# Hybrid transformer layer: dilated and stick-breaking attention, memory cross-attention, gated convolutional feed-forward

A Trainium2 kernel in Tile, and a series of changes to it. Each change is traced through the code, then its result is given.

The kernel runs one layer over 1024 tokens of width 1024, and most products split each fp32 operand into a float32r high part and remainder and sum three partial products in PSUM (`mm3`, or `qk` with stacked halves). A Python loop over ten head pairs alternates attention units with the projections of the next pair: six pairs run the four-stage dilated pipeline of `dil_step`, four run `sb_unit`, and `combine` merges the dilated groups. The PSUM pool holds eight banks under the tags `tr` (2), `mm` (3), `zz` (2) and `av` (1), and SBUF tiles rotate through tagged slots in `ap`, `bp` and later `xp`. Intermediate results pass through the DRAM tiles `ga_d`, `yt_d`, `o_d` and `rs_d`. No semaphore is written by hand: the tile framework derives the waits between engines and DMA queues from the tiles that each instruction reads and writes.

## The inputs

The reference program's inputs, by name, type and shape:

~~~text
x: float32 [1, 1024, 1024]
mem: float32 [1, 256, 1024]
ln_mix_g: float32 [1, 1024]
w_in: float32 [1, 1024, 5888]
b_gate: float32 [1, 2048]
w_branch_a: float32 [1, 256, 1024]
w_branch_b: float32 [1, 512, 1024]
w_out: float32 [1, 1024, 1024]
ln_x_g: float32 [1, 1024]
ln_mem_g: float32 [1, 1024]
w_xq: float32 [1, 1024, 512]
w_xkv: float32 [1, 1024, 1024]
w_xo: float32 [1, 512, 1024]
ln_ffn_g: float32 [1, 1024]
w_up: float32 [1, 1024, 5632]
conv_w: float32 [1, 3, 5632]
conv_b: float32 [1, 5632]
w_down: float32 [1, 2816, 1024]
ln_f_g: float32 [1024]
~~~

## The kernel

This version passes the check below.

~~~python
from contextlib import ExitStack
import concourse.bass as bass
import concourse.tile as tile
from concourse import mybir
from concourse._compat import with_exitstack
F32 = mybir.dt.float32
F32R = mybir.dt.float32r
AF = mybir.ActivationFunctionType
ALU = mybir.AluOpType
PSUM = bass.MemoryType.PSUM
DRAM = bass.MemoryType.DRAM
P = 128
T = 1024
D = 1024
NK = D // P
HT = 512
MEM = 256
EPS = 1e-6
NEG = -1.0e30
DIL = (1, 4, 16)
NA = 6
NS = 4
DFF = 2816
NF = DFF // P
OW = 132
NST = 11
NOST = 5
CPOS = 8
GATES = (0, 0, 0, 0, 0, 0, 0, 1, 1)
TAIL_MIX = 4
V_MIX, V_X, V_MEM, V_FFN, V_BG, V_CB, V_CW, V_N = 0, 8, 16, 24, 32, 48, 92, 224
@with_exitstack
def hybrid_layer(ctx: ExitStack, tc: tile.TileContext, x, xT, mem, memT, w_in, w_br, w_out, w_xq, w_xk, w_xv, w_xo, w_up,
                 w_down, vecs, ln_f, consts, tabs, out):
    nc = tc.nc
    cp = ctx.enter_context(tc.tile_pool(name="cp", bufs=1))
    dp = ctx.enter_context(tc.tile_pool(name="dp", bufs=1, space=DRAM))
    bp = ctx.enter_context(tc.tile_pool(name="bp", bufs=1))
    pp = ctx.enter_context(tc.tile_pool(name="pp", bufs=1, space=PSUM))
    ident = cp.tile([P, P], F32, name="ident")
    vec = cp.tile([P, V_N], F32, name="vec")
    neghalf = cp.tile([P, 8], F32, name="neghalf")
    ga_d = dp.tile([16, P, T], F32, name="ga_d")
    yt_d = dp.tile([6, P, T], F32, name="yt_d")
    o_d = dp.tile([T, NA * OW], F32, name="o_d")
    rs_d = dp.tile([T], F32, name="rs_d")
    def f(ap):
        return ap.bitcast(F32)
    def raw_w(dram, n=1024):
        raw = bp.tile([P, n], F32, tag="wr", name="wr", bufs=3)
        nc.sync.dma_start(raw, dram)
        return raw
    def split(raw):
        n = raw.shape[1]
        hi = bp.tile([P, n], F32R, tag="wh", name="wh", bufs=4)
        lo = bp.tile([P, n], F32R, tag="wl", name="wl", bufs=4)
        nc.scalar.activation(hi, raw, AF.Copy)
        nc.vector.tensor_tensor(lo, raw, f(hi), op=ALU.subtract)
        return hi, lo
    def wchunks(dram, n=1024, raw=None):
        raw = raw_w(dram, n) if raw is None else raw
        for c in range(0, n, 512):
            yield (c // P, ) + split(raw[:, c:min(n, c + 512)])
    def act2():
        hi = bp.tile([P, NK, HT], F32R, tag="a2h", name="a2h", bufs=2)
        lo = bp.tile([P, NK, HT], F32R, tag="a2l", name="a2l", bufs=2)
        return hi, lo
    def mm3(ps, wl, rl, first, last):
        (wh, wo), (rh, ro) = wl, rl
        nc.tensor.matmul(ps, wh, rh, start=first, stop=False)
        nc.tensor.matmul(ps, wh, ro, start=False, stop=False)
        nc.tensor.matmul(ps, wo, rh, start=False, stop=last)
    def hilo(hi, lo, ps, scale=None):
        if scale is None:
            nc.scalar.activation(hi, ps, AF.Copy)
            nc.vector.tensor_tensor(lo, ps, f(hi), op=ALU.subtract)
        else:
            nc.scalar.activation(hi, ps, AF.Copy, scale=scale)
            nc.vector.scalar_tensor_tensor(lo, ps, scale, f(hi), op0=ALU.mult, op1=ALU.subtract)
    def rstd(ss, n=1):
        nc.gpsimd.tensor_tensor(ss, ss, neghalf[:, :n], op=ALU.pow)
    def transpose_gain(xns, dst, gain):
        n = len(xns)
        for k in range(NK):
            tp = pp.tile([P, 512], F32, tag="tr", name="trg", bufs=2)
            for i, xn in enumerate(xns):
                nc.tensor.transpose(tp[:, i * P:(i + 1) * P], xn[:, k * P:(k + 1) * P], ident)
            hi, lo = dst(k)
            hilo(hi, lo, tp[:, :n * P], vec[:, gain + k:gain + k + 1])
    def row_bcast(cols, n):
        tp = pp.tile([P, 512], F32, tag="tr", name="trr", bufs=2)
        for i in range(n):
            nc.tensor.transpose(tp[:, i * P:(i + 1) * P], cols[:, i:i + 1].to_broadcast([P, P]), ident)
        return tp
    sa = ExitStack()
    ap = sa.enter_context(tc.tile_pool(name="ap", bufs=1, side="right"))
    nc.vector.memset(neghalf, -0.5)
    cst = ap.tile([P, 512], F32, name="cst")
    band = cst[:, 0:256]
    bdiag = cst[:, 256:384]
    strict = cst[:, 384:512]
    nT = [act2(), act2()]
    J0 = (0, 6, 12)
    nc.sync.dma_start(vec, vecs)
    raw0 = [raw_w(w_in[J0[0]])]
    ws0 = []
    for k in range(NK):
        xt = ap.tile([P, T], F32, tag="xs", name="xt", bufs=4)
        nc.sync.dma_start(xt, xT[k])
        if k < 2:
            raw0.append(raw_w(w_in[J0[k + 1]]))
        for h in range(2):
            hilo(nT[h][0][:, k], nT[h][1][:, k], xt[:, h * HT:(h + 1) * HT], vec[:, V_MIX + k:V_MIX + k + 1])
    nc.sync.dma_start(ident, consts[:, 0:P])
    nc.sync.dma_start(cst, consts[:, P:])
    rs8 = ap.tile([P, 8], F32, name="rs8")
    for t in range(8):
        xk = ap.tile([P, D], F32, tag="kg", name="xk", bufs=4)
        nc.sync.dma_start(xk, x[t * P:(t + 1) * P, :])
        nc.scalar.activation(xk, xk, AF.Square, accum_out=rs8[:, t:t + 1])
    nc.vector.tensor_scalar(rs8, rs8, 1.0 / D, EPS, op0=ALU.mult, op1=ALU.add)
    rstd(rs8, 8)
    rbc = ap.tile([P, T], F32, name="rbc")
    for q in range(2):
        nc.vector.tensor_copy(rbc[:, q * HT:(q + 1) * HT], row_bcast(rs8[:, 4 * q:4 * q + 4], 4))
    zsc = ap.tile([P, 2, 8], F32, name="zsc")
    nc.vector.tensor_scalar(zsc[:, 0], rs8, 0.125, None, op0=ALU.mult)
    nc.vector.tensor_scalar(zsc[:, 1], rs8, -0.125, None, op0=ALU.mult)
    nc.gpsimd.dma_start(rs_d.rearrange("(t p) -> p t", p=P), rs8)
    rs_perm = {1: rs8}
    def load_rs_perm():
        rs_perm[4] = ap.tile([P, 8], F32, name="rs_p1")
        rs_perm[16] = ap.tile([P, 8], F32, name="rs_p2")
        for r in range(4):
            nc.sync.dma_start(rs_perm[4][:, 2 * r:2 * r + 2], rs_d.rearrange("(c p r) -> r p c", c=2, r=4)[r])
        for e in range(2):
            nc.sync.dma_start(rs_perm[16][e * 64:(e + 1) * 64], rs_d.rearrange("(l b e) -> e l b", b=8, e=2)[e])
    def project(j):
        ps = [pp.tile([P, HT], F32, tag="mm", name="mm", bufs=3) for _ in range(2)]
        for k0, wh, wl in wchunks(w_in[j]):
            for h in range(2):
                for kk in range(4):
                    k, ks = k0 + kk, slice(kk * P, (kk + 1) * P)
                    mm3(ps[h], (wh[:, ks], wl[:, ks]), (nT[h][0][:, k], nT[h][1][:, k]), k == 0, k == NK - 1)
        return ps
    def project_first():
        bank = lambda tag, bufs: pp.tile([P, HT], F32, tag=tag, name="mm0", bufs=bufs)
        ps = [[bank("mm", 3), bank("mm", 3)], [bank("mm", 3), bank("av", 1)], [bank("zz", 2), bank("zz", 2)]]
        for c in range(2):
            ws = [split(raw0[j][:, c * 512:(c + 1) * 512]) for j in range(3)]
            for kk in range(4):
                k, ks = 4 * c + kk, slice(kk * P, (kk + 1) * P)
                for j in range(3):
                    for h in range(2):
                        mm3(ps[j][h], (ws[j][0][:, ks], ws[j][1][:, ks]), (nT[h][0][:, k], nT[h][1][:, k]), k == 0,
                            k == NK - 1)
        return dict(zip(J0, ps))
    ready = project_first()
    def projected(j):
        return ready.pop(j) if j in ready else project(j)
    def evac_rstd(j):
        ps = projected(j)
        xs = ap.tile([P, T], F32, tag="xs", name="xr", bufs=4)
        for h in range(2):
            hs = slice(h * HT, (h + 1) * HT)
            nc.vector.tensor_tensor(xs[:, hs], ps[h], rbc[:, hs], op=ALU.mult)
        return xs
    def gate(j):
        nc.gpsimd.dma_start(ga_d[j], evac_rstd(30 + j))
    def evac_perm(j, dil):
        ps = projected(j)
        xs = ap.tile([P, T], F32, tag="xs", name="xs", bufs=4)
        n = HT // dil
        for h in range(2):
            if dil == 1:
                nc.scalar.activation(xs[:, h * HT:(h + 1) * HT], ps[h], AF.Copy)
            else:
                nc.scalar.activation(xs.rearrange("p (r l) -> p r l", r=dil)[:, :, h * n:(h + 1) * n],
                                     ps[h].rearrange("p (l r) -> p r l", r=dil), AF.Copy)
        return xs
    def q_stacks(src):
        qa = ap.tile([P, T], F32R, tag="st", name="qa", bufs=NST)
        qb = ap.tile([P, T], F32R, tag="st", name="qb", bufs=NST)
        nc.scalar.activation(qa[0:64], src[0:64], AF.Copy)
        nc.scalar.activation(qb[64:128], src[64:128], AF.Copy)
        nc.vector.tensor_tensor(qa[64:128], src[0:64], f(qa[0:64]), op=ALU.subtract)
        nc.vector.tensor_tensor(qb[0:64], src[64:128], f(qb[64:128]), op=ALU.subtract)
        return qa, qb
    def k_stacks(src):
        kl = ap.tile([P, T], F32R, tag="st", name="kl", bufs=NST)
        kh = []
        for r in (0, 64):
            t = ap.tile([P, T], F32R, tag="st", name="kh", bufs=NST)
            a, b = slice(r, r + 64), slice(64 - r, 128 - r)
            nc.scalar.activation(t[a], src[a], AF.Copy)
            nc.vector.tensor_tensor(kl[a], src[a], f(t[a]), op=ALU.subtract)
            nc.gpsimd.dma_start(t[b], t[a])
            kh.append((t, kl, a))
        return kh
    def qk(z, q, k, i, c0, n):
        ql = q[:, i * P:(i + 1) * P]
        kh, kl, rows = k
        nc.tensor.matmul(z, ql, kh[:, c0:c0 + n], start=True, stop=False)
        nc.tensor.matmul(z, ql[rows], kl[rows, c0:c0 + n], start=False, stop=True)
    def v_tokens(xs, rs):
        v = ap.tile([P, 8, P], F32, tag="v", name="v", bufs=2)
        for q in range(2):
            tp = pp.tile([P, 512], F32, tag="tr", name="trv", bufs=2)
            for i in range(4):
                nc.tensor.transpose(tp[:, i * P:(i + 1) * P], xs[:, (4 * q + i) * P:(4 * q + i + 1) * P], ident)
            nc.vector.tensor_tensor(v[:, 4 * q:4 * q + 4, :], tp.rearrange("p (a b) -> p a b", a=4),
                                    rs[:, 4 * q:4 * q + 4].unsqueeze(2).to_broadcast([P, 4, P]), op=ALU.mult)
        return v
    tab = {}
    def rope(xs, g):
        if g not in tab:
            c = ap.tile([P, T], F32, tag="cos", name="cos")
            s = ap.tile([P, T], F32, tag="sin", name="sin")
            nc.sync.dma_start(c, tabs[g, 0])
            nc.sync.dma_start(s, tabs[g, 1])
            rp = rbc.rearrange("p (l r) -> p r l", r=DIL[g])
            for tb in (c, s):
                tv = tb.rearrange("p (r l) -> p r l", r=DIL[g])
                nc.vector.tensor_tensor(tv, tv, rp, op=ALU.mult)
            tab[g] = (c, s)
        c, s = tab[g]
        xw = ap.tile([P, T], F32, tag="xs", name="xw", bufs=4)
        for b in range(4):
            o = (b ^ 1) * 32
            nc.gpsimd.dma_start(xw[b * 32:(b + 1) * 32], xs[o:o + 32])
        nc.vector.tensor_tensor(xs, xs, c, op=ALU.mult)
        nc.gpsimd.tensor_tensor(xw, xw, s, op=ALU.mult)
        nc.vector.tensor_tensor(xs, xs, xw, op=ALU.add)
        return xs
    pairs = {}
    def proj_pair(p):
        st = pairs[p] = {}
        dil = DIL[p // 2] if p < NA else 1
        jq, jk, jv = (p, 6 + p, 12 + p) if p < NA else (18 + p - NA, 22 + p - NA, 26 + p - NA)
        def do_q():
            xs = evac_perm(jq, dil)
            if p < NA:
                rope(xs, p // 2)
            st["q"] = q_stacks(xs)
        def do_k():
            if p < NA:
                xs = evac_perm(jk, dil)
                rope(xs, p // 2)
            else:
                xs = evac_rstd(jk)
            st["k"] = k_stacks(xs)
        def do_v():
            st["v"] = v_tokens(evac_perm(jv, dil), rs_perm[dil])
        return [do_q, do_k, do_v]
    def dil_scores(us):
        st = pairs[us[0]["p"]]
        zs = [pp.tile([P, 2, 256], F32, tag="zz", name="zs", bufs=2) for _ in range(2)]
        for n_, u in enumerate(us):
            g, i = u["p"] // 2, u["i"]
            if g == 2:
                u["win"] = (i // 2) * 256, (i % 2) * P, P, bdiag, [i]
            elif i % (8 if g == 0 else 2) == 0:
                u["win"] = i * P, 0, P, band[:, 128:256], [i]
            else:
                u["win"] = (i - 1) * P, 0, 256, band, [i - 1, i]
            for a in range(2):
                qk(zs[a][:, n_], st["q"][a], st["k"][a], i, u["win"][0], 256)
        for n_, u in enumerate(us):
            _, c0, n, mask, u["blocks"] = u["win"]
            sp = u["sp"] = ap.tile([P, 2, 256], F32, tag="kg", name="sp", bufs=4)
            ost = u["ost"] = ap.tile([P, OW], F32, tag="ost", name="ost", bufs=NOST)
            nm = ap.tile([P, 2], F32, tag="nm", name="nm", bufs=3)
            for a in range(2):
                nc.vector.tensor_tensor_reduce(sp[:, a, :n], zs[a][:, n_, c0:c0 + n], mask, 1.0, NEG * 2,
                                               ALU.add, ALU.max, ost[:, 128 + a:129 + a])
            nc.vector.tensor_scalar(nm, ost[:, 128:130], -0.125, None, op0=ALU.mult)
            for a in range(2):
                nc.scalar.activation(sp[:, a, :n], sp[:, a, :n], AF.Exp, scale=0.125, bias=nm[:, a:a + 1],
                                     accum_out=ost[:, 130 + a:131 + a])
    def dil_turn(u):
        nb, sp = len(u["blocks"]), u["sp"]
        tp = pp.tile([P, 512], F32, tag="tr", name="trp", bufs=2)
        for a in range(2):
            for b in range(nb):
                o = (a * nb + b) * P
                nc.tensor.transpose(tp[:, o:o + P], sp[:, a, b * P:(b + 1) * P], ident)
        pt = u["pt"] = ap.tile([P, 512], F32, tag="at", name="pt", bufs=4)
        nc.scalar.activation(pt[:, :2 * nb * P], tp[:, :2 * nb * P], AF.Copy)
    def dil_read(u):
        nb, pt, v = len(u["blocks"]), u["pt"], pairs[u["p"]]["v"]
        av = pp.tile([P, 512], F32, tag="av", name="avd", bufs=1)
        for b in range(nb):
            for a in range(2):
                o = (a * nb + b) * P
                nc.tensor.matmul(av[a * 64:(a + 1) * 64, 0:P], v[:, u["blocks"][b], a * 64:(a + 1) * 64], pt[:, o:o + P],
                                 start=b == 0, stop=b == nb - 1)
        ot = u["ot"] = ap.tile([P, P], F32, tag="ot", name="ot", bufs=2)
        nc.scalar.activation(ot, av[:, 0:P], AF.Copy)
    def dil_store(u):
        p, i, ost = u["p"], u["i"], u["ost"]
        to = pp.tile([P, 512], F32, tag="tr", name="tro", bufs=2)
        nc.tensor.transpose(to[:, 0:P], u["ot"], ident)
        nc.vector.tensor_copy(ost[:, 0:128], to[:, 0:P])
        cols = slice(p * OW, (p + 1) * OW)
        if p < 2:
            nc.gpsimd.dma_start(o_d[i * P:(i + 1) * P, cols], ost)
        elif p < 4:
            r, b = i // 2, i % 2
            nc.gpsimd.dma_start(o_d.rearrange("(l r) c -> r l c", r=4)[r, b * P:(b + 1) * P, cols], ost)
        else:
            for e in range(2):
                nc.gpsimd.dma_start(o_d.rearrange("(l r) c -> r l c", r=16)[2 * i + e, :, cols],
                                    ost[e * 64:(e + 1) * 64])
    dil = [dict(p=n // 8, i=n % 8) for n in range(8 * NA)]
    def dil_step(n):
        if n % 2 == 0 and n < len(dil):
            dil_scores(dil[n:n + 2])
        for d, stage in enumerate((dil_turn, dil_read, dil_store)):
            if 0 <= n - d - 1 < len(dil):
                stage(dil[n - d - 1])
    def combine(t4):
        tps = [pp.tile([P, 512], F32, tag="tr", name="trc", bufs=2) for _ in range(2)]
        for q in range(4):
            t = t4 * 4 + q
            c = ap.tile([P, 3, 2, OW], F32, tag="kg", name="cmb", bufs=4)
            nc.gpsimd.dma_start(c.rearrange("p a b c -> p (a b c)"), o_d[t * P:(t + 1) * P, :])
            m = c[:, :, :, 128:130]
            l = c[:, :, :, 130:132]
            w = ap.tile([P, 8, 2, 2], F32, tag="cw", name="cw", bufs=2)
            mx = w[:, 3]
            nc.vector.tensor_tensor(mx, m[:, 0], m[:, 1], op=ALU.max)
            nc.vector.tensor_tensor(mx, mx, m[:, 2], op=ALU.max)
            e = w[:, 0:3]
            for g in range(3):
                nc.vector.tensor_tensor(e[:, g], m[:, g], mx, op=ALU.subtract)
            nc.scalar.activation(e.rearrange("p a b c -> p (a b c)"), e.rearrange("p a b c -> p (a b c)"), AF.Exp,
                                 scale=0.125)
            el = w[:, 4:7]
            for g in range(3):
                nc.vector.tensor_tensor(el[:, g], e[:, g], l[:, g], op=ALU.mult)
            nc.vector.tensor_tensor(el[:, 0], el[:, 0], el[:, 1], op=ALU.add)
            nc.vector.tensor_tensor(el[:, 0], el[:, 0], el[:, 2], op=ALU.add)
            nc.vector.reciprocal(w[:, 7], el[:, 0])
            y = ap.tile([P, 2, 2, 64], F32, tag="ost", name="ycmb", bufs=NOST)
            ys = ap.tile([P, 2, 2, 64], F32, tag="at", name="yscr", bufs=4)
            for g in range(3):
                nc.vector.tensor_tensor(e[:, g], e[:, g], w[:, 7], op=ALU.mult)
                dst = y if g == 0 else ys
                for b in range(2):
                    nc.vector.tensor_tensor(dst[:, b], c[:, g, b, 0:128].rearrange("p (h d) -> p h d", h=2),
                                            e[:, g, b].unsqueeze(2).to_broadcast([P, 2, 64]), op=ALU.mult)
                if g:
                    nc.vector.tensor_tensor(y, y, ys, op=ALU.add)
            for b in range(2):
                nc.tensor.transpose(tps[b][:, q * P:(q + 1) * P], y[:, b].rearrange("p h d -> p (h d)"), ident)
        for b in range(2):
            ye = ap.tile([P, 512], F32, tag="at", name="ye", bufs=4)
            nc.scalar.activation(ye, tps[b], AF.Copy)
            nc.gpsimd.dma_start(yt_d[b, :, t4 * HT:(t4 + 1) * HT], ye)
    av_cur = {}
    def sb_unit(p, i):
        st = pairs[p]
        L = P * (i + 1)
        if i % 4 == 0:
            av_cur[p] = pp.tile([P, 512], F32, tag="av", name="avs", bufs=1)
        av = av_cur[p]
        pieces = [(0, L)] if L <= 512 else ([(0, 384), (384, 640)] if L == 640 else [(0, 512), (512, L)])
        ats = []
        for a in range(2):
            kp = ap.tile([P, T], F32, tag="kg", name="kp", bufs=4)
            gg = ap.tile([P, T], F32, tag="kg", name="gg", bufs=4)
            for c0, c1 in pieces:
                z = pp.tile([P, 512], F32, tag="zz", name="zz", bufs=2)
                n = max(c1 - c0, 256)
                qk(z[:, :n], st["q"][a], st["k"][a], i, c0, n)
                n = c1 - c0
                if c1 == L:
                    nc.vector.tensor_tensor(z[:, n - P:n], z[:, n - P:n], strict, op=ALU.add)
                nc.scalar.activation(kp[:, c0:c1], z[:, :n], AF.Sigmoid, scale=zsc[:, 1, i:i + 1])
                nc.scalar.activation(gg[:, c0:c1], z[:, :n], AF.Sigmoid, scale=zsc[:, 0, i:i + 1])
            rev = kp[:, L - 1::-1] if L == T else kp[:, 0:L][:, ::-1]
            nc.vector.tensor_tensor_scan(rev, rev, rev, 1.0, op0=ALU.mult, op1=ALU.bypass)
            nc.vector.tensor_tensor(gg[:, 0:L - 1], gg[:, 0:L - 1], kp[:, 1:L], op=ALU.mult)
            at = []
            for b0 in range(0, i + 1, 4):
                nb = min(4, i + 1 - b0)
                tp = pp.tile([P, 512], F32, tag="tr", name="tra", bufs=2)
                for b in range(nb):
                    nc.tensor.transpose(tp[:, b * P:(b + 1) * P], gg[:, (b0 + b) * P:(b0 + b + 1) * P], ident)
                s = ap.tile([P, 512], F32, tag="at", name="at", bufs=4)
                nc.scalar.activation(s[:, :nb * P], tp[:, :nb * P], AF.Copy)
                at.append(s)
            ats.append(at)
        for b in range(i + 1):
            for a in range(2):
                nc.tensor.matmul(av[a * 64:(a + 1) * 64, (i % 4) * P:(i % 4 + 1) * P],
                                 st["v"][:, b, a * 64:(a + 1) * 64], ats[a][b // 4][:, (b % 4) * P:(b % 4 + 1) * P],
                                 start=b == 0, stop=b == i)
        if i % 4 == 3:
            ye = ap.tile([P, 512], F32, tag="at", name="ye", bufs=4)
            nc.vector.tensor_copy(ye, av)
            nc.gpsimd.dma_start(yt_d[2 + p - NA, :, (i // 4) * HT:(i // 4 + 1) * HT], ye)
    for fn in proj_pair(0):
        fn()
    load_rs_perm()
    gates = list(range(16))
    for p in range(NA + NS):
        units = [(dil_step, (8 * p + i,)) if p < NA else (sb_unit, (p, i)) for i in range(8)]
        if p == NA:
            units[CPOS:CPOS] = [(combine, (0,)), (combine, (1,))]
            units = [(dil_step, (8 * NA + i,)) for i in range(3)] + units
        gemms = [(fn, ()) for fn in proj_pair(p + 1)] if p + 1 < NA + NS else []
        ng = len(gates) if p == NA + NS - 1 else GATES[p]
        for _ in range(ng):
            gemms.append((gate, (gates.pop(0),)))
        nu, ngm = len(units), len(gemms)
        if p == NA + NS - 1:
            ngm = TAIL_MIX
        k = 0
        for u, (fn, a) in enumerate(units):
            while k < ngm and k * nu <= u * ngm:
                gemms[k][0](*gemms[k][1])
                k += 1
            fn(*a)
        while k < len(gemms):
            gemms[k][0](*gemms[k][1])
            k += 1
    def quad(name):
        return [pp.tile([P, HT], F32, tag="mm", name=name, bufs=3) for _ in range(3)] + [
            pp.tile([P, HT], F32, tag="av", name=name, bufs=1)]
    def tok_gemm(th, ch, nkg, wdram, lhs, done):
        ps = quad("mmt")
        for kg in range(nkg):
            ws = list(wchunks(wdram[ch, kg]))
            lh = [lhs(2 * kg + kk) for kk in range(2)]
            for t in range(4):
                ts_ = slice(t * P, (t + 1) * P)
                for kk in range(2):
                    lhi, llo = lh[kk]
                    mm3(ps[t], (lhi[:, ts_], llo[:, ts_]), ws[kk][1:], kg == 0 and kk == 0, kg == nkg - 1 and kk == 1)
        for t in range(4):
            done(4 * th + t, ch, ps[t])
    ssq = {}
    def residual(t, ch, ps):
        hs = h[t][:, ch * HT:(ch + 1) * HT]
        nc.vector.tensor_tensor(hs, ps, hs, op=ALU.add)
        if ch == 0:
            ssq[t] = bp.tile([P, 2], F32, tag="ss", name="ss", bufs=16)
        ss = ssq[t]
        nc.scalar.activation(ps, hs, AF.Square, accum_out=ss[:, ch:ch + 1])
        nc.vector.tensor_scalar(ss[:, ch:ch + 1], ss[:, ch:ch + 1], 1.0 / D, ss[:, 0:1] if ch else EPS, op0=ALU.mult,
                                op1=ALU.add)
        if ch:
            rstd(ss[:, 1:2])
    def norm_T(th, gain, scaled):
        hi, lo = act2()
        xns = []
        for t in range(4 * th, 4 * th + 4):
            rs = ssq[t][:, 1:2]
            if scaled:
                xn = xp.tile([P, D], F32, tag="xb", name="xn", bufs=NXB)
                nc.vector.tensor_scalar(xn, h[t], rs, None, op0=ALU.mult)
                xns.append(xn)
            else:
                xns.append(h[t])
                nc.vector.tensor_scalar(rs, rs, XS, None, op0=ALU.mult)
        transpose_gain(xns, lambda k: (hi[:, k], lo[:, k]), gain)
        return hi, lo
    yT = []
    for j in range(6):
        raw = raw_w(yt_d[j])
        hi = ap.tile([P, T], F32R, tag="st", name="yh", bufs=NST)
        lo = ap.tile([P, T], F32R, tag="st" if j else "v", name="yl", bufs=NST if j else 2)
        nc.scalar.activation(hi, raw, AF.Copy)
        nc.vector.tensor_tensor(lo, raw, f(hi), op=ALU.subtract)
        yT.append((hi, lo))
    merged = [act2(), act2()]
    for m in range(NK):
        gs = []
        for j in (m, 8 + m):
            g = ap.tile([P, T], F32, tag="kg", name="g", bufs=4)
            nc.sync.dma_start(g, ga_d[j])
            nc.scalar.activation(g, g, AF.Sigmoid, bias=vec[:, V_BG + j:V_BG + j + 1])
            gs.append(g)
        ws = []
        for _, wh, wl in wchunks(w_br[m], 768):
            ws += [(wh[:, c:c + P], wl[:, c:c + P]) for c in range(0, wh.shape[1], P)]
        for th in range(2):
            hs = slice(th * HT, (th + 1) * HT)
            pa = pp.tile([P, HT], F32, tag="mm", name="pa", bufs=3)
            pbr = pp.tile([P, HT], F32, tag="mm", name="pbr", bufs=3)
            for j in range(6):
                yh, yl = yT[j]
                mm3(pa if j < 2 else pbr, ws[j], (yh[:, hs], yl[:, hs]), j in (0, 2), j in (1, 5))
            ga, gb = gs[0][:, hs], gs[1][:, hs]
            nc.vector.tensor_tensor(ga, pa, ga, op=ALU.mult)
            nc.vector.tensor_tensor(gb, pbr, gb, op=ALU.mult)
            nc.vector.tensor_tensor(ga, ga, gb, op=ALU.add)
            hilo(merged[th][0][:, m], merged[th][1][:, m], ga)
    sa.close()
    hpool = ctx.enter_context(tc.tile_pool(name="hpool", bufs=1))
    h = []
    for t in range(8):
        ht = hpool.tile([P, D], F32, name=f"h{t}")
        nc.gpsimd.dma_start(ht, x[t * P:(t + 1) * P, :])
        h.append(ht)
    xp = ctx.enter_context(tc.tile_pool(name="xp", bufs=1, side="right"))
    XS = P ** -0.5
    NXB = 14
    NEARLY = 2
    carry = xp.tile([P, 2 * NF, 2], F32, name="carry")
    gF = xp.tile([P, D], F32, name="gF")
    nc.gpsimd.dma_start(gF, bass.AP(tensor=ln_f.tensor, offset=ln_f.offset, ap=[[0, P], [1, D]]))
    def slot(shape, dt, name):
        return xp.tile(shape, dt, tag="xb", name=name, bufs=NXB)
    KV = {}
    def mem_prep():
        KT = KV["k"] = (slot([P, 4, MEM], F32R, "kth"), slot([P, 4, MEM], F32R, "ktl"))
        VM = KV["v"] = (slot([P, 2, HT], F32R, "vmh"), slot([P, 2, HT], F32R, "vml"))
        mh = [slot([P, 4, MEM], F32R, "mh") for _ in range(2)]
        ml = [slot([P, 4, MEM], F32R, "ml") for _ in range(2)]
        for c in range(2):
            mr = slot([P, 4, MEM], F32, "mr")
            nc.gpsimd.dma_start(mr, memT[c])
            for kk in range(4):
                g = V_MEM + 4 * c + kk
                hilo(mh[c][:, kk], ml[c][:, kk], mr[:, kk], vec[:, g:g + 1])
        rsm = xp.tile([P, 2], F32, name="rsm")
        for t in range(2):
            mt = slot([P, D], F32, "mt")
            nc.gpsimd.dma_start(mt, mem[t * P:(t + 1) * P, :])
            nc.scalar.activation(mt, mt, AF.Square, accum_out=rsm[:, t:t + 1])
        nc.vector.tensor_scalar(rsm, rsm, 1.0 / D, EPS, op0=ALU.mult, op1=ALU.add)
        rstd(rsm, 2)
        rbm = slot([P, MEM], F32, "rbm")
        nc.vector.tensor_copy(rbm, row_bcast(rsm, 2)[:, :MEM])
        KV["m"] = mh, ml, rsm, rbm
    def mem_kv():
        KT, VM, (mh, ml, rsm, rbm) = KV["k"], KV["v"], KV["m"]
        for j in range(4):
            ps = pp.tile([P, MEM], F32, tag="mm", name="pk", bufs=3)
            for k0, wh, wl in wchunks(w_xk[j]):
                for kk in range(4):
                    k, ks = k0 + kk, slice(kk * P, (kk + 1) * P)
                    mm3(ps, (wh[:, ks], wl[:, ks]), (mh[k // 4][:, k % 4], ml[k // 4][:, k % 4]), k == 0, k == NK - 1)
            kf = slot([P, MEM], F32, "kf")
            nc.vector.tensor_tensor(kf, ps, rbm, op=ALU.mult)
            hilo(KT[0][:, j], KT[1][:, j], kf)
        ps = [pp.tile([P, HT], F32, tag="mm", name="pv", bufs=3) for _ in range(2)]
        for kg in range(4):
            for k0, wh, wl in wchunks(w_xv[kg]):
                k = 2 * kg + k0 // 4
                for t in range(2):
                    ts_ = slice(t * P, (t + 1) * P)
                    mm3(ps[t], (mh[k // 4][:, k % 4, ts_], ml[k // 4][:, k % 4, ts_]), (wh, wl), k == 0, k == NK - 1)
        for t in range(2):
            hilo(VM[0][:, t], VM[1][:, t], ps[t], rsm[:, t:t + 1])
    def w_out_half(th):
        hi, lo = merged[th]
        for ch in range(2):
            tok_gemm(th, ch, 4, w_out, lambda k: (hi[:, k], lo[:, k]), residual)
    def feat_gemm(ps, dram, n2):
        for k0, wh, wl in wchunks(dram):
            for kk in range(4):
                k, ks = k0 + kk, slice(kk * P, (kk + 1) * P)
                mm3(ps, (wh[:, ks], wl[:, ks]), (n2[0][:, k], n2[1][:, k]), k == 0, k == NK - 1)
    def pair_tile(name):
        t = slot([P, 2, HT], F32R, name)
        return t[:, 0], t[:, 1]
    def xq_half(n2):
        q = []
        for j in range(4):
            ps = pp.tile([P, HT], F32, tag="mm", name="pq", bufs=3)
            feat_gemm(ps, w_xq[j], n2)
            q.append(pair_tile("q"))
            hilo(*q[j], ps)
        return q
    def x_att(th, q):
        o, pts = [], {}
        KT, VM = KV["k"], KV["v"]
        def soft(hp, t):
            ts_ = slice(t * P, (t + 1) * P)
            z = pp.tile([P, 2, MEM], F32, tag="zz", name="zx", bufs=2)
            for e in range(2):
                hd = 2 * hp + e
                mm3(z[:, e], (q[hd][0][:, ts_], q[hd][1][:, ts_]), (KT[0][:, hd], KT[1][:, hd]), True, True)
            sc = ssq[4 * th + t][:, 1:2]
            sm = xp.tile([P, 3, 2], F32, tag="sm", name="sm", bufs=4)
            nc.vector.reduce_max(sm[:, 0], z, axis=mybir.AxisListType.X)
            nc.vector.tensor_scalar(sm[:, 0], sm[:, 0], sc, -1.0, op0=ALU.mult, op1=ALU.mult)
            if t % 2 == 0:
                pts[hp, t // 2] = slot([P, 2, 2, MEM], F32, "pr")
            pr = pts[hp, t // 2][:, t % 2]
            for e in range(2):
                nc.scalar.activation(pr[:, e], z[:, e], AF.Exp, scale=sc, bias=sm[:, 0, e:e + 1],
                                     accum_out=sm[:, 1, e:e + 1])
            nc.vector.reciprocal(sm[:, 2], sm[:, 1])
            for e in range(2):
                nc.vector.tensor_scalar(pr[:, e], pr[:, e], sm[:, 2, e:e + 1], None, op0=ALU.mult)
        def read(hp, e):
            hd = 2 * hp + e
            pl = []
            for mt in range(2):
                tp = pp.tile([P, 512], F32, tag="tr", name="trx", bufs=2)
                for t in range(4):
                    nc.tensor.transpose(tp[:, t * P:(t + 1) * P], pts[hp, t // 2][:, t % 2, e, mt * P:(mt + 1) * P], ident)
                pl.append(pair_tile("pt"))
                hilo(*pl[mt], tp)
            av = pp.tile([P, HT], F32, tag="zz", name="avx", bufs=2)
            for mt in range(2):
                vs = slice(hd * P, (hd + 1) * P)
                mm3(av, (VM[0][:, mt, vs], VM[1][:, mt, vs]), pl[mt], mt == 0, mt == 1)
            o.append(pair_tile("o"))
            hilo(*o[hd], av)
        for hp in range(2):
            for t in range(4):
                soft(hp, t)
            for e in range(2):
                read(hp, e)
        return o
    def xo_half(th, o):
        for ch in range(2):
            tok_gemm(th, ch, 2, w_xo, lambda k: o[k], residual)
    def up_pair(th, fp, acts):
        if fp < NEARLY:
            a2 = xp.tile([P, 2, HT], F32, tag="act", name="act", bufs=NEARLY)
        else:
            a2 = slot([P, 2, HT], F32, "act")
        for e in range(2):
            fi = 2 * fp + e
            ys = []
            for j in (fi, NF + fi):
                ps = pp.tile([P, HT], F32, tag="mm", name="pu", bufs=3)
                feat_gemm(ps, w_up[j], n3[th])
                u = xp.tile([P, HT + 2], F32, tag="u", name="u", bufs=2)
                y = xp.tile([P, HT], F32, tag="y", name="y", bufs=4)
                if th == 0:
                    nc.gpsimd.memset(u[:, 0:2], 0.0)
                else:
                    nc.gpsimd.tensor_copy(u[:, 0:2], carry[:, j])
                nc.scalar.activation(u[:, 2:], ps, AF.Copy)
                cw = V_CW + 3 * j
                nc.scalar.activation(y, ps, AF.Identity, scale=vec[:, cw + 2:cw + 3], bias=vec[:, V_CB + j:V_CB + j + 1])
                if th == 0:
                    nc.gpsimd.tensor_copy(carry[:, j], u[:, HT:HT + 2])
                nc.vector.scalar_tensor_tensor(y, u[:, 1:HT + 1], vec[:, cw + 1:cw + 2], y, op0=ALU.mult, op1=ALU.add)
                nc.vector.scalar_tensor_tensor(y, u[:, 0:HT], vec[:, cw:cw + 1], y, op0=ALU.mult, op1=ALU.add)
                ys.append(y)
            nc.scalar.activation(ys[0], ys[0], AF.Silu)
            nc.vector.tensor_tensor(a2[:, e], ys[0], ys[1], op=ALU.mult)
            acts.append(a2[:, e])
    def down_half(th, acts):
        fo = bp.tile([P, 4, D], F32, tag="a2h", name="fo", bufs=2)
        def lhs(k):
            hl = pair_tile("ahl")
            hilo(*hl, acts[k])
            return hl
        def final(t, ch, ps):
            residual(t, ch, ps)
            hs = slice(ch * HT, (ch + 1) * HT)
            ft = fo[:, t % 4]
            nc.vector.tensor_tensor(ft[:, hs], h[t][:, hs], gF[:, hs], op=ALU.mult)
            if ch:
                rs = ssq[t][:, 1:2]
                nc.vector.tensor_scalar(ft[:, 0:HT], ft[:, 0:HT], rs, None, op0=ALU.mult)
                nc.scalar.activation(ft[:, HT:], ft[:, HT:], AF.Copy, scale=rs)
                nc.sync.dma_start(out[t * P:(t + 1) * P, :], ft)
        for ch in range(2):
            tok_gemm(th, ch, NF // 2, w_down, lhs, final)
    NP_ = NF // 2
    mem_prep()
    w_out_half(0)
    n2 = [norm_T(0, V_X, False)]
    mem_kv()
    q0 = xq_half(n2[0])
    o0 = x_att(0, q0)
    w_out_half(1)
    n2.append(norm_T(1, V_X, False))
    xo_half(0, o0)
    n3 = [norm_T(0, V_FFN, True)]
    q1 = xq_half(n2[1])
    o1 = x_att(1, q1)
    acts = [[], []]
    for fp in range(NEARLY + 1):
        up_pair(0, fp, acts[0])
    xo_half(1, o1)
    n3.append(norm_T(1, V_FFN, True))
    for fp in range(NEARLY + 1, NP_):
        up_pair(0, fp, acts[0])
    down_half(0, acts[0])
    for fp in range(NP_):
        up_pair(1, fp, acts[1])
    down_half(1, acts[1])
def _tables():
    import numpy as np
    half = 32
    inv = (1.0 / (np.float32(10000.0) ** (np.arange(half, dtype=np.float32) * np.float32(2.0 / 64)))).astype(np.float32)
    ang = np.arange(T, dtype=np.float32)[:, None] * inv[None, :]
    cos, sin = np.cos(ang).astype(np.float32), np.sin(ang).astype(np.float32)
    c = np.concatenate([cos, cos, cos, cos], 1).T
    s = np.concatenate([-sin, sin, -sin, sin], 1).T
    tabs = np.stack([np.stack([a.reshape(P, T // d, d).transpose(0, 2, 1).reshape(P, T) for a in (c, s)]) for d in DIL])
    a = np.arange(P)[:, None]
    k = np.arange(256)[None, :]
    dist = a - k + P
    band = np.where((dist >= 0) & (dist <= P), 0.0, NEG)
    k = np.arange(P)[None, :]
    bd = np.where((a >= k) & (a // 64 == k // 64), 0.0, NEG)
    st = np.where(k < a, 0.0, NEG)
    consts = np.concatenate([np.eye(P), band, bd, st], 1).astype(np.float32)
    return np.ascontiguousarray(tabs.astype(np.float32)), np.ascontiguousarray(consts)
def _lay_out(i):
    import numpy as np
    a = {k: np.asarray(v) for k, v in i.items()}
    c = np.ascontiguousarray
    def feat(w, nk=None):
        k, n = w.shape
        return c(w.reshape(k // P, P, n // P, P).transpose(2, 1, 0, 3).reshape(n // P, P, k))
    def tok(w):
        k, n = w.shape
        return c(w.reshape(k // 256, 2, P, n // HT, HT).transpose(3, 0, 2, 1, 4).reshape(n // HT, k // 256, P, 1024))
    def col(v):
        return v.reshape(-1, P).T
    w_in = feat(a["w_in"][0])
    w_br = c(np.concatenate([feat(a["w_branch_a"][0]), feat(a["w_branch_b"][0])], 2))
    cw = a["conv_w"][0].reshape(3, 2 * NF, P).transpose(2, 1, 0).reshape(P, -1)
    vecs = c(np.concatenate([col(a["ln_mix_g"][0]), col(a["ln_x_g"][0]), col(a["ln_mem_g"][0]), col(a["ln_ffn_g"][0]),
                             col(a["b_gate"][0]), col(a["conv_b"][0]), cw], 1))
    tabs, consts = _tables()
    xkv = a["w_xkv"][0]
    return {
        "x": c(a["x"][0]), "xT": c(a["x"][0].T.reshape(NK, P, T)), "mem": c(a["mem"][0]),
        "memT": c(a["mem"][0].reshape(MEM, 2, 4, P).transpose(1, 3, 2, 0)), "w_in": w_in, "w_br": w_br, "w_out": tok(a["w_out"][0]),
        "w_xq": feat(a["w_xq"][0]), "w_xk": feat(xkv[:, :512]), "w_xv": tok(xkv[:, 512:])[0],
        "w_xo": tok(a["w_xo"][0]), "w_up": feat(a["w_up"][0]), "w_down": tok(a["w_down"][0]),
        "vecs": vecs, "ln_f": c(a["ln_f_g"]), "consts": consts, "tabs": tabs,
    }
def _program(arrays):
    import concourse.bacc as _bacc
    import concourse.tile as _tile
    from concourse import mybir as _mybir
    nc = _bacc.Bacc("TRN2", target_bir_lowering=False, num_devices=1)
    args = [nc.dram_tensor(f"in_{n}_dram", a.shape, _mybir.dt.from_np(a.dtype), kind="ExternalInput").ap()
            for n, a in arrays.items()]
    args.append(nc.dram_tensor("out_0_dram", (T, D), F32, kind="ExternalOutput").ap())
    with _tile.TileContext(nc, schedule_with_timeline_sim=True) as tc:
        hybrid_layer(tc, *args)
    return nc
def kernel(**inputs):
    from concourse.bass_utils import run_bass_kernel_spmd as _run
    arrays = _lay_out(inputs)
    nc = _program(arrays)
    r = _run(nc, [{f"in_{n}_dram": a for n, a in arrays.items()}], core_ids=[0])
    return r.results[0]["out_0_dram"].reshape(1, T, D)
~~~

## The check

Each version is built for the chip and then run in the instruction-level simulator with its race detector on. The run must end, and the outputs must be finite and agree with the reference within bounds. A version can fail by a data race (a PSUM bank conflict among them), a semaphore race, a deadlock, NaN or inf, wrong values, a read of memory that it has not written, or a refusal by the build. The simulator fills memory that was never written with NaN and refuses most reads of bytes that still belong to an earlier tile. Tile gives a tile its slot at its first write; tiles of one tag take their slots in the order in which the code first writes them, while other ready work may be reordered; a deadlock over slots is found when the kernel is built.

## Change 1, to the kernel above

~~~diff
--- before.py
+++ after.py
@@ -341,7 +341,7 @@
             nc.vector.tensor_tensor(el[:, 0], el[:, 0], el[:, 1], op=ALU.add)
             nc.vector.tensor_tensor(el[:, 0], el[:, 0], el[:, 2], op=ALU.add)
             nc.vector.reciprocal(w[:, 7], el[:, 0])
-            y = ap.tile([P, 2, 2, 64], F32, tag="ost", name="ycmb", bufs=NOST)
+            y = ap.tile([P, 2, 2, 64], F32, tag="ost", name="ycmb", bufs=3)
             ys = ap.tile([P, 2, 2, 64], F32, tag="at", name="yscr", bufs=4)
             for g in range(3):
                 nc.vector.tensor_tensor(e[:, g], e[:, g], w[:, 7], op=ALU.mult)
~~~

The tile `y` in `combine`, which shares the tag `ost` with the tiles of `dil_scores`, now asks for `bufs=3` instead of `bufs=NOST`. Two things are to be checked: whether the pool `ap` accepts and resolves two `bufs` values for the one tag `ost`, and whether the slots that tag ends up with cover every `ost` tile held from `dil_scores` to `dil_store`.

In pool `ap` the tag `ost` is first requested in `dil_scores` with `bufs=NOST`, and `NOST = 5`. The line `y = ap.tile([P, 2, 2, 64], F32, tag="ost", name="ycmb", bufs=3)` requests the same tag in the same pool with 3. Tiles of one tag share one set of `bufs` slots, sized to the largest of them, so a tag has a single count. The rest of the code keeps to this: the tile `yl` switches `bufs=NST if j else 2` exactly where its tag switches between `st` and `v`. The two requests for `ost` contradict each other.

In code order the pipeline holds up to five `ost` tiles. At an even step n, `dil_scores` takes tiles for units n and n+1 while n-3, n-2 and n-1 still wait for `dil_store`. That demand is never tested. Both requests are made while the kernel is traced, `dil_scores` from pass 0 and `combine` in pass 6, so the build stops at the `ycmb` request.

Verdict: the build refuses it.

Result: the version was refused by the build.

~~~text
AssertionError: In a pool, same tags must have the same bufs, align_bytes and offset, but bufs 3 != 5 or align_bytes 32 != 32 or offset None != None for ost
  line 752, in kernel: nc = _program(arrays)
  line 747, in _program: hybrid_layer(tc, *args)
  line 424, in hybrid_layer: fn(*a)
  line 344, in combine: y = ap.tile([P, 2, 2, 64], F32, tag="ost", name="ycmb", bufs=3)
~~~

## Change 2, to the kernel above

~~~diff
--- before.py
+++ after.py
@@ -132,9 +132,9 @@
         rs_perm[4] = ap.tile([P, 8], F32, name="rs_p1")
         rs_perm[16] = ap.tile([P, 8], F32, name="rs_p2")
         for r in range(4):
-            nc.sync.dma_start(rs_perm[4][:, 2 * r:2 * r + 2], rs_d.rearrange("(c p r) -> r p c", c=2, r=4)[r])
+            nc.gpsimd.dma_start(rs_perm[4][:, 2 * r:2 * r + 2], rs_d.rearrange("(c p r) -> r p c", c=2, r=4)[r])
         for e in range(2):
-            nc.sync.dma_start(rs_perm[16][e * 64:(e + 1) * 64], rs_d.rearrange("(l b e) -> e l b", b=8, e=2)[e])
+            nc.gpsimd.dma_start(rs_perm[16][e * 64:(e + 1) * 64], rs_d.rearrange("(l b e) -> e l b", b=8, e=2)[e])
     def project(j):
         ps = [pp.tile([P, HT], F32, tag="mm", name="mm", bufs=3) for _ in range(2)]
         for k0, wh, wl in wchunks(w_in[j]):
@@ -407,8 +407,7 @@
     for p in range(NA + NS):
         units = [(dil_step, (8 * p + i,)) if p < NA else (sb_unit, (p, i)) for i in range(8)]
         if p == NA:
-            units[CPOS:CPOS] = [(combine, (0,)), (combine, (1,))]
-            units = [(dil_step, (8 * NA + i,)) for i in range(3)] + units
+            units = [(dil_step, (8 * NA + i,)) for i in range(3)] + [(combine, (0,)), (combine, (1,))] + units
         gemms = [(fn, ()) for fn in proj_pair(p + 1)] if p + 1 < NA + NS else []
         ng = len(gates) if p == NA + NS - 1 else GATES[p]
         for _ in range(ng):
~~~

The loads of `rs_perm[4]` and `rs_perm[16]` move from the sync queue to the gpsimd queue, and the two `combine` units now run before the `sb_unit` calls of their pass instead of after them. Two things are to be checked: whether each permuted load reads `rs_d` after its write has landed, and whether every `dil_store` write to `o_d` precedes the `combine` read of it.

`rs_d` is a tile of the DRAM pool `dp`. Its writer is `nc.gpsimd.dma_start(rs_d.rearrange("(t p) -> p t", p=P), rs8)`, and the six loads now stand on the same queue. Sharing a queue does not make a write land before a later read. The order comes from the tracked read-after-write on `rs_d`, which makes each load wait for the write's completion. The loads are plain F32 copies, legal on gpsimd. Four cover columns 0 to 7 of `rs_perm[4]`, two cover partitions 0 to 127 of `rs_perm[16]`, and the first reader is `v_tokens` for pair 2.

In pass 6 the list is `dil_step` 48, 49, 50, then both `combine` units, then eight `sb_unit` calls. With `dil[n - d - 1]` and d = 2, those steps store units 45, 46 and 47, so all 48 stores precede `combine`. Each pair's eight units write 1024 rows of `o_d`, and the tracked dependency orders the reads. `combine` holds two `tr` tiles until each `ye` copy and takes no `av` tile, so no slot that `sb_unit` takes is held for a later reader.

Verdict: it passes the check.

Result: the version passed the check.

## Change 3, on top of change 2

~~~diff
--- before.py
+++ after.py
@@ -25,8 +25,7 @@
 OW = 132
 NST = 11
 NOST = 5
-CPOS = 8
-GATES = (0, 0, 0, 0, 0, 0, 0, 1, 1)
+GATES = (0, 0, 0, 0, 0, 0, 1, 1, 1)
 TAIL_MIX = 4
 V_MIX, V_X, V_MEM, V_FFN, V_BG, V_CB, V_CW, V_N = 0, 8, 16, 24, 32, 48, 92, 224
 @with_exitstack
@@ -127,14 +126,13 @@
     nc.vector.tensor_scalar(zsc[:, 0], rs8, 0.125, None, op0=ALU.mult)
     nc.vector.tensor_scalar(zsc[:, 1], rs8, -0.125, None, op0=ALU.mult)
     nc.gpsimd.dma_start(rs_d.rearrange("(t p) -> p t", p=P), rs8)
-    rs_perm = {1: rs8}
-    def load_rs_perm():
-        rs_perm[4] = ap.tile([P, 8], F32, name="rs_p1")
-        rs_perm[16] = ap.tile([P, 8], F32, name="rs_p2")
-        for r in range(4):
-            nc.gpsimd.dma_start(rs_perm[4][:, 2 * r:2 * r + 2], rs_d.rearrange("(c p r) -> r p c", c=2, r=4)[r])
-        for e in range(2):
-            nc.gpsimd.dma_start(rs_perm[16][e * 64:(e + 1) * 64], rs_d.rearrange("(l b e) -> e l b", b=8, e=2)[e])
+    rs_p1 = ap.tile([P, 8], F32, name="rs_p1")
+    rs_p2 = ap.tile([P, 8], F32, name="rs_p2")
+    for r in range(4):
+        nc.gpsimd.dma_start(rs_p1[:, 2 * r:2 * r + 2], rs_d.rearrange("(c p r) -> r p c", c=2, r=4)[r])
+    for e in range(2):
+        nc.gpsimd.dma_start(rs_p2[e * 64:(e + 1) * 64], rs_d.rearrange("(l b e) -> e l b", b=8, e=2)[e])
+    rs_perm = {1: rs8, 4: rs_p1, 16: rs_p2}
     def project(j):
         ps = [pp.tile([P, HT], F32, tag="mm", name="mm", bufs=3) for _ in range(2)]
         for k0, wh, wl in wchunks(w_in[j]):
@@ -252,31 +250,29 @@
         def do_v():
             st["v"] = v_tokens(evac_perm(jv, dil), rs_perm[dil])
         return [do_q, do_k, do_v]
-    def dil_scores(us):
-        st = pairs[us[0]["p"]]
-        zs = [pp.tile([P, 2, 256], F32, tag="zz", name="zs", bufs=2) for _ in range(2)]
-        for n_, u in enumerate(us):
-            g, i = u["p"] // 2, u["i"]
-            if g == 2:
-                u["win"] = (i // 2) * 256, (i % 2) * P, P, bdiag, [i]
-            elif i % (8 if g == 0 else 2) == 0:
-                u["win"] = i * P, 0, P, band[:, 128:256], [i]
-            else:
-                u["win"] = (i - 1) * P, 0, 256, band, [i - 1, i]
-            for a in range(2):
-                qk(zs[a][:, n_], st["q"][a], st["k"][a], i, u["win"][0], 256)
-        for n_, u in enumerate(us):
-            _, c0, n, mask, u["blocks"] = u["win"]
-            sp = u["sp"] = ap.tile([P, 2, 256], F32, tag="kg", name="sp", bufs=4)
-            ost = u["ost"] = ap.tile([P, OW], F32, tag="ost", name="ost", bufs=NOST)
-            nm = ap.tile([P, 2], F32, tag="nm", name="nm", bufs=3)
-            for a in range(2):
-                nc.vector.tensor_tensor_reduce(sp[:, a, :n], zs[a][:, n_, c0:c0 + n], mask, 1.0, NEG * 2,
-                                               ALU.add, ALU.max, ost[:, 128 + a:129 + a])
-            nc.vector.tensor_scalar(nm, ost[:, 128:130], -0.125, None, op0=ALU.mult)
-            for a in range(2):
-                nc.scalar.activation(sp[:, a, :n], sp[:, a, :n], AF.Exp, scale=0.125, bias=nm[:, a:a + 1],
-                                     accum_out=ost[:, 130 + a:131 + a])
+    def dil_scores(u):
+        p, i = u["p"], u["i"]
+        g, st = p // 2, pairs[p]
+        if g == 2:
+            win, c0, n, mask, blocks = (i // 2) * 256, (i % 2) * P, P, bdiag, [i]
+        elif i % (8 if g == 0 else 2) == 0:
+            win, c0, n, mask, blocks = i * P, 0, P, band[:, 128:256], [i]
+        else:
+            win, c0, n, mask, blocks = (i - 1) * P, 0, 256, band, [i - 1, i]
+        ps = pp.tile([P, 512], F32, tag="zz", name="zs", bufs=2)
+        sp = ap.tile([P, 2, 256], F32, tag="kg", name="sp", bufs=4)
+        ost = ap.tile([P, OW], F32, tag="ost", name="ost", bufs=NOST)
+        nm = ap.tile([P, 2], F32, tag="nm", name="nm", bufs=3)
+        for a in range(2):
+            qk(ps[:, a * 256:(a + 1) * 256], st["q"][a], st["k"][a], i, win, 256)
+        for a in range(2):
+            nc.vector.tensor_tensor_reduce(sp[:, a, :n], ps[:, a * 256 + c0:a * 256 + c0 + n], mask, 1.0, NEG * 2,
+                                           ALU.add, ALU.max, ost[:, 128 + a:129 + a])
+        nc.vector.tensor_scalar(nm, ost[:, 128:130], -0.125, None, op0=ALU.mult)
+        for a in range(2):
+            nc.scalar.activation(sp[:, a, :n], sp[:, a, :n], AF.Exp, scale=0.125, bias=nm[:, a:a + 1],
+                                 accum_out=ost[:, 130 + a:131 + a])
+        u.update(blocks=blocks, sp=sp, ost=ost)
     def dil_turn(u):
         nb, sp = len(u["blocks"]), u["sp"]
         tp = pp.tile([P, 512], F32, tag="tr", name="trp", bufs=2)
@@ -313,11 +309,9 @@
                                     ost[e * 64:(e + 1) * 64])
     dil = [dict(p=n // 8, i=n % 8) for n in range(8 * NA)]
     def dil_step(n):
-        if n % 2 == 0 and n < len(dil):
-            dil_scores(dil[n:n + 2])
-        for d, stage in enumerate((dil_turn, dil_read, dil_store)):
-            if 0 <= n - d - 1 < len(dil):
-                stage(dil[n - d - 1])
+        for d, stage in enumerate((dil_scores, dil_turn, dil_read, dil_store)):
+            if 0 <= n - d < len(dil):
+                stage(dil[n - d])
     def combine(t4):
         tps = [pp.tile([P, 512], F32, tag="tr", name="trc", bufs=2) for _ in range(2)]
         for q in range(4):
@@ -402,7 +396,6 @@
             nc.gpsimd.dma_start(yt_d[2 + p - NA, :, (i // 4) * HT:(i // 4 + 1) * HT], ye)
     for fn in proj_pair(0):
         fn()
-    load_rs_perm()
     gates = list(range(16))
     for p in range(NA + NS):
         units = [(dil_step, (8 * p + i,)) if p < NA else (sb_unit, (p, i)) for i in range(8)]
~~~

`dil_scores` now handles one unit per step with both heads in one `zz` tile, the permuted loads from `rs_d` move ahead of `project`, and pass 6 now takes one gate. Two things are to be checked: whether each head's `qk` sum in `ps` is complete before the other head's `start=True` in that bank, and whether `rs_p1` and `rs_p2` receive finished `rs_d` values.

`ps` is `[P, 512]` F32, 2048 bytes per partition, so both heads lie in one bank. `qk` issues a `start=True` matmul and a `stop=True` matmul for head 0, then the same for head 1. Head 1's start clears written-bits and no data, and head 0 has no later matmul, so the flags cost no sum.

`rs_p1` and `rs_p2` read `rs_d`, a DRAM tile written by the preceding DMA from `rs8`. The tracked dependency makes each load wait for that write's completion, so the values are finished.

What decides is the `stop=True` matmul, `ql[rows]` against `kl[rows, c0:c0 + n]`. `rows` is 0 to 63 for head 0 and 64 to 127 for head 1: two 64-row tiles of the array, each writing 256 columns on all 128 partitions of this bank. The Trainium skill, "PSUM — Partial Sum Buffer", states that row tiles of one tiling mode may not write one bank and quadrant together and that software must synchronize them; the rule names the bank, so disjoint columns do not help. The first instruction of another engine to read `ps` is `tensor_tensor_reduce`, after both, so no wait on PE between the two proves head 0's matmul done. Unit 0 already races.

Verdict: it fails with a data race.

Result: the version failed with a data race.

~~~text
PsumBankConflict: PSUM bank conflict (core 0): PE WRITE(zs_501) and the earlier PE WRITE(zs_501) both use PSUM bank 6, partitions 0-31, and nothing orders them: the earlier instruction is PE instruction #250 and engine PE is only synchronized with PE instructions through #209. PSUM collision: two Tensor Engine matmuls from different row tiles (stationary operands at SBUF partitions 0 and 64, tiling mode 64x128) write the same PSUM bank quadrant (partitions 0-127 and 0-127) without ordering. The PE array runs different row tiles of one tiling mode concurrently; on trn2 this is NRT error 1004 (PSUM_COLLISION) at 4 or more fp32 columns per matmul and silently wrong sums at 1-2 columns. Order the two with a semaphore wait, or put them on different banks. (neuron-cc's scheduler fences such pairs, in a pass concourse does not run; Tile serializes the accesses to each PSUM bank.)
[cut]
~~~

## Change 4, on top of change 2

~~~diff
--- before.py
+++ after.py
@@ -25,7 +25,6 @@
 OW = 132
 NST = 11
 NOST = 5
-CPOS = 8
 GATES = (0, 0, 0, 0, 0, 0, 0, 1, 1)
 TAIL_MIX = 4
 V_MIX, V_X, V_MEM, V_FFN, V_BG, V_CB, V_CW, V_N = 0, 8, 16, 24, 32, 48, 92, 224
@@ -252,31 +251,29 @@
         def do_v():
             st["v"] = v_tokens(evac_perm(jv, dil), rs_perm[dil])
         return [do_q, do_k, do_v]
-    def dil_scores(us):
-        st = pairs[us[0]["p"]]
-        zs = [pp.tile([P, 2, 256], F32, tag="zz", name="zs", bufs=2) for _ in range(2)]
-        for n_, u in enumerate(us):
-            g, i = u["p"] // 2, u["i"]
-            if g == 2:
-                u["win"] = (i // 2) * 256, (i % 2) * P, P, bdiag, [i]
-            elif i % (8 if g == 0 else 2) == 0:
-                u["win"] = i * P, 0, P, band[:, 128:256], [i]
-            else:
-                u["win"] = (i - 1) * P, 0, 256, band, [i - 1, i]
-            for a in range(2):
-                qk(zs[a][:, n_], st["q"][a], st["k"][a], i, u["win"][0], 256)
-        for n_, u in enumerate(us):
-            _, c0, n, mask, u["blocks"] = u["win"]
-            sp = u["sp"] = ap.tile([P, 2, 256], F32, tag="kg", name="sp", bufs=4)
-            ost = u["ost"] = ap.tile([P, OW], F32, tag="ost", name="ost", bufs=NOST)
-            nm = ap.tile([P, 2], F32, tag="nm", name="nm", bufs=3)
-            for a in range(2):
-                nc.vector.tensor_tensor_reduce(sp[:, a, :n], zs[a][:, n_, c0:c0 + n], mask, 1.0, NEG * 2,
-                                               ALU.add, ALU.max, ost[:, 128 + a:129 + a])
-            nc.vector.tensor_scalar(nm, ost[:, 128:130], -0.125, None, op0=ALU.mult)
-            for a in range(2):
-                nc.scalar.activation(sp[:, a, :n], sp[:, a, :n], AF.Exp, scale=0.125, bias=nm[:, a:a + 1],
-                                     accum_out=ost[:, 130 + a:131 + a])
+    def dil_scores(u):
+        p, i = u["p"], u["i"]
+        g, st = p // 2, pairs[p]
+        if g == 2:
+            win, c0, n, mask, blocks = (i // 2) * 256, (i % 2) * P, P, bdiag, [i]
+        elif i % (8 if g == 0 else 2) == 0:
+            win, c0, n, mask, blocks = i * P, 0, P, band[:, 128:256], [i]
+        else:
+            win, c0, n, mask, blocks = (i - 1) * P, 0, 256, band, [i - 1, i]
+        ps = pp.tile([P, 512], F32, tag="zz", name="zs", bufs=2)
+        sp = ap.tile([P, 2, 256], F32, tag="kg", name="sp", bufs=4)
+        ost = ap.tile([P, OW], F32, tag="ost", name="ost", bufs=NOST)
+        nm = ap.tile([P, 2], F32, tag="nm", name="nm", bufs=3)
+        for a in range(2):
+            qk(ps[:, a * 256:(a + 1) * 256], st["q"][a], st["k"][a], i, win, 256)
+        for a in range(2):
+            nc.vector.tensor_tensor_reduce(sp[:, a, :n], ps[:, a * 256 + c0:a * 256 + c0 + n], mask, 1.0, NEG * 2,
+                                           ALU.add, ALU.max, ost[:, 128 + a:129 + a])
+        nc.vector.tensor_scalar(nm, ost[:, 128:130], -0.125, None, op0=ALU.mult)
+        for a in range(2):
+            nc.scalar.activation(sp[:, a, :n], sp[:, a, :n], AF.Exp, scale=0.125, bias=nm[:, a:a + 1],
+                                 accum_out=ost[:, 130 + a:131 + a])
+        u.update(blocks=blocks, sp=sp, ost=ost)
     def dil_turn(u):
         nb, sp = len(u["blocks"]), u["sp"]
         tp = pp.tile([P, 512], F32, tag="tr", name="trp", bufs=2)
@@ -313,11 +310,9 @@
                                     ost[e * 64:(e + 1) * 64])
     dil = [dict(p=n // 8, i=n % 8) for n in range(8 * NA)]
     def dil_step(n):
-        if n % 2 == 0 and n < len(dil):
-            dil_scores(dil[n:n + 2])
-        for d, stage in enumerate((dil_turn, dil_read, dil_store)):
-            if 0 <= n - d - 1 < len(dil):
-                stage(dil[n - d - 1])
+        for d, stage in enumerate((dil_scores, dil_turn, dil_read, dil_store)):
+            if 0 <= n - d < len(dil):
+                stage(dil[n - d])
     def combine(t4):
         tps = [pp.tile([P, 512], F32, tag="tr", name="trc", bufs=2) for _ in range(2)]
         for q in range(4):
~~~

`dil_scores` now takes one unit per step, with both heads in one `zz` tile, becomes the first stage of `dil_step`, and the constant `CPOS` is removed. Two things are to be checked: whether `NOST` slots cover all `ost` tiles held between `dil_scores` and `dil_store`, and whether the three closing `dil_step` calls still carry the last unit through `dil_store` before `combine`.

At step n the stages run in the order scores n, turn n-1, read n-2, store n-3. When `dil_scores` takes an `ost` tile, units n-3, n-2 and n-1 still hold theirs, which makes four tiles against `NOST = 5`. The slots suffice.

The closing steps 48, 49 and 50 skip `dil_scores`, because n is not below 48, and reach `dil_store` for units 45, 46 and 47 before `combine`. `CPOS` has no reader in the version it starts from.

The third place is the `zz` tile `ps`: 512 F32 columns, one 2 KiB bank, holding head 0 in columns 0 to 255 and head 1 in 256 to 511. In `qk` the accumulating matmul takes `ql[rows]` and `kl[rows, c0:c0 + n]`, with `rows` starting at partition 0 for head 0 and 64 for head 1. These are different row tiles of one 64-row mode, which the array can run concurrently. The Trainium skill, "PSUM — Partial Sum Buffer", gives a collision for such writes to one bank and quadrant. Both outputs span all four quadrants, and no wait on PE between the two proves head 0's matmul done, since the only readers of `ps` follow both heads. The two writes race in `ps`.

Verdict: it fails with a data race.

Result: the version failed with a data race.

~~~text
PsumBankConflict: PSUM bank conflict (core 0): PE WRITE(zs_501) and the earlier PE WRITE(zs_501) both use PSUM bank 6, partitions 0-31, and nothing orders them: the earlier instruction is PE instruction #223 and engine PE is only synchronized with PE instructions through #209. PSUM collision: two Tensor Engine matmuls from different row tiles (stationary operands at SBUF partitions 0 and 64, tiling mode 64x128) write the same PSUM bank quadrant (partitions 0-127 and 0-127) without ordering. The PE array runs different row tiles of one tiling mode concurrently; on trn2 this is NRT error 1004 (PSUM_COLLISION) at 4 or more fp32 columns per matmul and silently wrong sums at 1-2 columns. Order the two with a semaphore wait, or put them on different banks. (neuron-cc's scheduler fences such pairs, in a pass concourse does not run; Tile serializes the accesses to each PSUM bank.)
[cut]
~~~

## Change 5, to the kernel above

~~~diff
--- before.py
+++ after.py
@@ -25,7 +25,7 @@
 OW = 132
 NST = 11
 NOST = 5
-CPOS = 8
+CPOS = 3
 GATES = (0, 0, 0, 0, 0, 0, 0, 1, 1)
 TAIL_MIX = 4
 V_MIX, V_X, V_MEM, V_FFN, V_BG, V_CB, V_CW, V_N = 0, 8, 16, 24, 32, 48, 92, 224
@@ -252,31 +252,29 @@
         def do_v():
             st["v"] = v_tokens(evac_perm(jv, dil), rs_perm[dil])
         return [do_q, do_k, do_v]
-    def dil_scores(us):
-        st = pairs[us[0]["p"]]
-        zs = [pp.tile([P, 2, 256], F32, tag="zz", name="zs", bufs=2) for _ in range(2)]
-        for n_, u in enumerate(us):
-            g, i = u["p"] // 2, u["i"]
-            if g == 2:
-                u["win"] = (i // 2) * 256, (i % 2) * P, P, bdiag, [i]
-            elif i % (8 if g == 0 else 2) == 0:
-                u["win"] = i * P, 0, P, band[:, 128:256], [i]
-            else:
-                u["win"] = (i - 1) * P, 0, 256, band, [i - 1, i]
-            for a in range(2):
-                qk(zs[a][:, n_], st["q"][a], st["k"][a], i, u["win"][0], 256)
-        for n_, u in enumerate(us):
-            _, c0, n, mask, u["blocks"] = u["win"]
-            sp = u["sp"] = ap.tile([P, 2, 256], F32, tag="kg", name="sp", bufs=4)
-            ost = u["ost"] = ap.tile([P, OW], F32, tag="ost", name="ost", bufs=NOST)
-            nm = ap.tile([P, 2], F32, tag="nm", name="nm", bufs=3)
-            for a in range(2):
-                nc.vector.tensor_tensor_reduce(sp[:, a, :n], zs[a][:, n_, c0:c0 + n], mask, 1.0, NEG * 2,
-                                               ALU.add, ALU.max, ost[:, 128 + a:129 + a])
-            nc.vector.tensor_scalar(nm, ost[:, 128:130], -0.125, None, op0=ALU.mult)
-            for a in range(2):
-                nc.scalar.activation(sp[:, a, :n], sp[:, a, :n], AF.Exp, scale=0.125, bias=nm[:, a:a + 1],
-                                     accum_out=ost[:, 130 + a:131 + a])
+    def dil_scores(u):
+        p, i = u["p"], u["i"]
+        g, st = p // 2, pairs[p]
+        if g == 2:
+            win, c0, n, mask, blocks = (i // 2) * 256, (i % 2) * P, P, bdiag, [i]
+        elif i % (8 if g == 0 else 2) == 0:
+            win, c0, n, mask, blocks = i * P, 0, P, band[:, 128:256], [i]
+        else:
+            win, c0, n, mask, blocks = (i - 1) * P, 0, 256, band, [i - 1, i]
+        ps = pp.tile([P, 512], F32, tag="zz", name="zs", bufs=2)
+        sp = ap.tile([P, 2, 256], F32, tag="kg", name="sp", bufs=4)
+        ost = ap.tile([P, OW], F32, tag="ost", name="ost", bufs=NOST)
+        nm = ap.tile([P, 2], F32, tag="nm", name="nm", bufs=3)
+        for a in range(2):
+            qk(ps[:, a * 256:(a + 1) * 256], st["q"][a], st["k"][a], i, win, 256)
+        for a in range(2):
+            nc.vector.tensor_tensor_reduce(sp[:, a, :n], ps[:, a * 256 + c0:a * 256 + c0 + n], mask, 1.0, NEG * 2,
+                                           ALU.add, ALU.max, ost[:, 128 + a:129 + a])
+        nc.vector.tensor_scalar(nm, ost[:, 128:130], -0.125, None, op0=ALU.mult)
+        for a in range(2):
+            nc.scalar.activation(sp[:, a, :n], sp[:, a, :n], AF.Exp, scale=0.125, bias=nm[:, a:a + 1],
+                                 accum_out=ost[:, 130 + a:131 + a])
+        u.update(blocks=blocks, sp=sp, ost=ost)
     def dil_turn(u):
         nb, sp = len(u["blocks"]), u["sp"]
         tp = pp.tile([P, 512], F32, tag="tr", name="trp", bufs=2)
@@ -313,11 +311,9 @@
                                     ost[e * 64:(e + 1) * 64])
     dil = [dict(p=n // 8, i=n % 8) for n in range(8 * NA)]
     def dil_step(n):
-        if n % 2 == 0 and n < len(dil):
-            dil_scores(dil[n:n + 2])
-        for d, stage in enumerate((dil_turn, dil_read, dil_store)):
-            if 0 <= n - d - 1 < len(dil):
-                stage(dil[n - d - 1])
+        for d, stage in enumerate((dil_scores, dil_turn, dil_read, dil_store)):
+            if 0 <= n - d < len(dil):
+                stage(dil[n - d])
     def combine(t4):
         tps = [pp.tile([P, 512], F32, tag="tr", name="trc", bufs=2) for _ in range(2)]
         for q in range(4):
~~~

`dil_scores` now handles one unit per step with both heads in one `zz` tile, and `CPOS = 3` places the `combine` units after the third `sb_unit`. Two things are to be checked: whether both heads' `qk` groups keep their sums in the shared bank of `ps`, and whether `combine` can take its `tr`, `kg` and `at` slots while `av_cur` holds an unfinished `av` tile.

`ps` has 512 F32 columns, exactly one 2 KiB bank, and head a uses columns `a * 256` to `(a + 1) * 256`. Head 1's `start=True` clears the bank's written-bits only after head 0's `stop=True` in program order, and data stay, so the flags are harmless. The row tiles are not. `k_stacks` returns `(t, kl, a)` with `a` equal to partitions 0 to 63, then 64 to 127, and `qk` issues its second matmul with `ql[rows]` as stationary operand. Head 0 therefore writes this bank from the row tile at 0 and head 1 from the row tile at 64, each over 256 columns and 128 partitions.

The Trainium skill, "TensorE: Matmul & The Clock Gate", has matmuls in distinct row groups run concurrently. Between row tiles of one tiling mode, program order fixes which starts and ends first, not that the first has left the bank before the second writes it, and the two may not write one bank and quadrant at once. PE waits on nothing between them that proves head 0's matmul done, because `tensor_tensor_reduce` reads `ps` after both. The writes race.

With `CPOS = 3`, `combine` follows `sb_unit` 2. It takes `tr`, `kg` and `at` slots that each unit has released and never asks for `av`, so the open tile in `av_cur` blocks nothing.

Verdict: it fails with a data race.

Result: the version failed with a data race.

~~~text
PsumBankConflict: PSUM bank conflict (core 0): PE WRITE(zs_501) and the earlier PE WRITE(zs_501) both use PSUM bank 6, partitions 0-31, and nothing orders them: the earlier instruction is PE instruction #219 and engine PE is only synchronized with PE instructions through #206. PSUM collision: two Tensor Engine matmuls from different row tiles (stationary operands at SBUF partitions 0 and 64, tiling mode 64x128) write the same PSUM bank quadrant (partitions 0-127 and 0-127) without ordering. The PE array runs different row tiles of one tiling mode concurrently; on trn2 this is NRT error 1004 (PSUM_COLLISION) at 4 or more fp32 columns per matmul and silently wrong sums at 1-2 columns. Order the two with a semaphore wait, or put them on different banks. (neuron-cc's scheduler fences such pairs, in a pass concourse does not run; Tile serializes the accesses to each PSUM bank.)
[cut]
~~~
